# A change to a kernel

A Trainium2 kernel in Tile. Each change is traced through the code before it is run; then its result is given, and at the end why.

## The inputs

From the reference program:

~~~python
D_MODEL = 1024
BATCH = 1
SEQ = 512
DEPTH = 1
GRID_W = 64
CTX_LEN = 256
EPS = 1e-6
GLA_HEADS = 4
GLA_DK = D_MODEL // 2 // GLA_HEADS
GLA_DV = D_MODEL // GLA_HEADS
GLA_QK = GLA_HEADS * GLA_DK
GLA_V = GLA_HEADS * GLA_DV
GLA_RANK = 16
GLA_TAU = 16.0
GLA_CHUNK = 64
SSM_INNER = 2 * D_MODEL
SSM_HEADDIM = 64
SSM_HEADS = SSM_INNER // SSM_HEADDIM
SSM_GROUPS = 4
SSM_HPG = SSM_HEADS // SSM_GROUPS
SSM_STATE = 128
SSM_BC = SSM_GROUPS * SSM_STATE
SSM_CONV = 4
CONV_LEFT = 2
SSM_CONV_DIM = SSM_INNER + 2 * SSM_BC
SSM_CHUNK = 128
D_FF = ((8 * D_MODEL // 3 + 255) // 256) * 256
IN_WIDTHS = (GLA_QK, GLA_QK, GLA_V, GLA_V, GLA_RANK, GLA_RANK,
             SSM_INNER, SSM_INNER, SSM_BC, SSM_BC, SSM_HEADS, SSM_HEADS,
             D_MODEL, D_MODEL)
D_IN = sum(IN_WIDTHS)
_first_inputs = first_inputs
_narrow_inputs = first_inputs
DEPTH_2 = 2
HEAD_DIM = 64
A_GROUPS = 4
A_WIDTH = A_GROUPS * HEAD_DIM
A_CHUNK = 128
B_HEADS = 4
B_WIDTH = B_HEADS * HEAD_DIM
def setup_inputs(seed=0):
    out = dict(first_inputs(seed))
    for name, value in second_inputs(seed + 1).items():
        if name != "x":
            out[name + "_2"] = value
    return out
def setup_inputs(seed=0):
    import zlib
    import numpy as np
    out = dict(_drawn_inputs(seed))
    spreads = {}
    factors = {}
    for name, (base, spread) in spreads.items():
        noise = np.random.default_rng([zlib.crc32(name.encode()), seed]).standard_normal(out[name].shape)
        drawn = base * np.exp(spread * noise) if base else spread * noise
        out[name] = __import__('jax').numpy.asarray(drawn.astype(out[name].dtype))
    for name, factor in factors.items():
        out[name] = (out[name] * factor).astype(out[name].dtype)
    return out
~~~

## The kernel

This version passes the check below. Parts that the changes do not touch are left out, as marked.

~~~python
from contextlib import ExitStack, nullcontext
import numpy as np
import concourse.bass as bass
import concourse.tile as tile
from concourse import mybir
F32 = mybir.dt.float32
F32R = mybir.dt.float32r
BF = mybir.dt.bfloat16
I32 = mybir.dt.int32
AF = mybir.ActivationFunctionType
OP = mybir.AluOpType
PSUM = bass.MemoryType.PSUM
DRAM = bass.MemoryType.DRAM
P = 128
D = 1024
S = 512
CTX = 256
NK = D // P
FF = 2816
NF = FF // P
EPS = 1e-6
LN_EPS = 1e-5
ALPHA = 4.0 ** 0.25
_WIDTHS = [512, 512, 1024, 1024, 16, 16, 2048, 2048, 512, 512, 32, 32, 1024, 1024]
_NAMES = ["q", "k", "v", "r", "lrf", "lrb", "z", "xs", "bm", "cm", "dtf", "dtb", "ga", "gb"]
def _feat(w, nc=1):
    K, C = w.shape
    n = 128 * nc
    return np.ascontiguousarray(w.reshape(K // P, P, C // n, n).transpose(2, 1, 0, 3).reshape(C // n, P, K // P * n))
def _tok(w, kk, n):
    K, C = w.shape
    return np.ascontiguousarray(
        w.reshape(K // (P * kk), kk, P, C // n, n).transpose(3, 0, 2, 1, 4).reshape(C // n, K // (P * kk), P, kk * n))
def _col(v):
    return np.asarray(v).reshape(-1, P).T
def _pad(a, rows):
    a = np.asarray(a)
    return np.concatenate([a, np.zeros((rows - a.shape[0],) + a.shape[1:], a.dtype)], 0)
class _Pack:
    def __init__(self):
        self.at, self.parts, self.n = {}, [], 0
    def add(self, name, a):
        a = np.ascontiguousarray(a, dtype=np.float32)
        assert a.shape[0] == P and a.ndim == 2, (name, a.shape)
        self.at[name] = (self.n, a.shape[1])
        self.parts.append(a)
        self.n += a.shape[1]
def prep(x):
    A = {}
    g = {k: np.asarray(v) for k, v in x.items()}
    w_in = g["w_in"][0]
    off, at = 0, {}
    for n, w in zip(_NAMES, _WIDTHS):
        at[n] = (off, w)
        off += w
    def cols(n, a=0, b=None):
        o, w = at[n]
        return w_in[:, o + a:o + (w if b is None else b)]
# ... lines 59 to 175 left out
    def __init__(self, *t):
        self.t = t
    def __getitem__(self, i):
        return self.t[i // 2][:, (i % 2) * 256:(i % 2) * 256 + 256]
def build(tc, I, out, at, dbg=None, stop=None):
    nc = tc.nc
    V, SC, G, PE = nc.vector, nc.scalar, nc.gpsimd, nc.tensor
    M_, A_, S_ = OP.mult, OP.add, OP.subtract
    es = ExitStack()
    cp = es.enter_context(tc.tile_pool(name="cp", bufs=1))
    wp = es.enter_context(tc.tile_pool(name="wp", bufs=3))
    dp = es.enter_context(tc.tile_pool(name="dp", bufs=1, space=DRAM))
    cnt = [0]
    pools = []
    def nm(s):
        cnt[0] += 1
        return f"{s}_{cnt[0]}"
    class phase:
        def __init__(self, name):
            self.name = name
        def __enter__(self):
            self.es = ExitStack()
            pools.append(self.es.enter_context(tc.tile_pool(name=self.name, bufs=1)))
            return pools[-1]
        def __exit__(self, *a):
            pools.pop()
            return self.es.__exit__(*a)
    pending, last, recent = {}, {}, [None]
    nosync = mybir.DependencyInfo(mybir.DependencyClass.NoSync, mybir.DependencyReason.DATA)
    def new(pool, shape, dt, tag, bufs):
        t = pool.tile(shape, dt, tag=tag, bufs=bufs, name=nm(tag))
        pending[t.tensor.name] = (id(pool), tag)
        return t
    def note(o, ins):
        key = pending.pop(o.tensor.name, None)
        if key is not None:
            if key in last:
                tc.add_manual_dep(ins.ins, last[key].name, nosync, reason="slot order")
            last[key] = ins.ins
        recent[0] = ins.ins.name
        return ins
    def T(shape, tag, bufs=1, dt=F32, pool=None):
        return new(pool or pools[-1], shape, dt, tag, bufs)
    def W(tag, bufs=1, n=512, pool=None):
        return T([P, n], tag, bufs, F32, pool)
    banks = []
    class psum:
        def __init__(self, **tags):
            self.tags = tags
            assert sum(tags.values()) <= 8
        def __enter__(self):
            self.es = ExitStack()
            self.pool = self.es.enter_context(tc.tile_pool(name=nm("ps"), bufs=1, space=PSUM))
            banks.append(self)
        def __exit__(self, *a):
            banks.pop()
            return self.es.__exit__(*a)
    def PS(tag="sm"):
        return new(banks[-1].pool, [P, 512], F32, tag, banks[-1].tags[tag])
    def act(o, i, f, bias=0.0, scale=1.0, acc=None):
        ins = SC.activation(o, i, f, bias=bias, scale=scale, **({"accum_out": acc} if acc is not None else {}))
        note(o, ins)
        if acc is not None:
            note(acc, ins)
    def copy(o, i, scale=1.0):
        note(o, SC.activation(o, i, AF.Copy, scale=scale))
    def tt(o, a, b, op, e=V):
        note(o, e.tensor_tensor(o, a, b, op=op))
    def ts(o, a, s1, s2, op0, op1=None, e=V):
        if op1 is None:
            note(o, e.tensor_scalar(o, a, s1, None, op0=op0))
        else:
            note(o, e.tensor_scalar(o, a, s1, s2, op0=op0, op1=op1))
    def stt(o, a, s, b, op0, op1, e=V):
        note(o, e.scalar_tensor_tensor(o, a, s, b, op0=op0, op1=op1))
    def mm(o, l, r, st, sp):
        return note(o, PE.matmul(o, l, r, start=st, stop=sp))
    def load(o, i):
        return note(o, nc.sync.dma_start(o, i))
    def memset(o, v):
        return note(o, V.memset(o, v))
    def recip(o, i):
        note(o, V.reciprocal(o, i))
    def scan(o, d0, d1):
        note(o, V.tensor_tensor_scan(o, d0, d1, 0.0, op0=M_, op1=A_))
    C = cp.tile([P, I["cols"].shape[1]], F32, name="C")
    load(C, I["cols"])
    KC = cp.tile([P, I["consts"].shape[1]], F32, name="KC")
    def col(n, a=0, b=None):
        o, w = at[1][n]
        return C[:, o + a:o + (w if b is None else b)]
    def con(n):
        o, w = at[3][n]
        return KC[:, o:o + w]
    ones_b = cp.tile([P, 2], BF, name="ones_b")
    memset(ones_b, 1.0)
    mhalf = cp.tile([P, 1], F32, name="mhalf")
    memset(mhalf, -0.5)
    def rsq(a):
        tt(a, a, mhalf.to_broadcast(list(a.shape)), OP.pow, e=G)
    ident = con("ident")
    def tr(o, i):
        p = i.shape[0]
        note(o, PE.transpose(o, i, ident[:p, :p]))
    def wload(src, n=1024):
        raw = new(wp, [P, n], F32, "wr", 3)
        i = load(raw, src)
        if late[0]:
            tc.add_manual_dep(i.ins, late[0], nosync, reason="not before")
        return raw
    late = [None]
    spare = [False]
    def feed(src, n=1024, soon=True, gate=None, e=V):
        with tc.high_priority() if soon else nullcontext():
            raw = wload(src, n)
            if gate is not None:
                r2 = raw.rearrange("p (k c) -> p k c", k=2)
                tt(r2, r2, gate[:, None, :].to_broadcast([P, 2, 512]), M_, e=G)
            hi = new(wp, [P, n], F32R, "wh", 4)
            lo = new(wp, [P, n], F32R, "wl", 4)
            if spare[0]:
                ts(hi, raw, 1.0, None, M_)
                tt(lo, raw, hi.bitcast(F32), S_, e=G)
            else:
                copy(hi, raw)
                tt(lo, raw, hi.bitcast(F32), S_, e=e)
        return hi, lo
    def split(src, hl):
        copy(hl[0], src)
        tt(hl[1], src, hl[0].bitcast(F32), S_)
    PACE = (3, 3, 3, 3, 5, 4, 4, 1)
    pace = []
    def mm3(o, L, R, st, sp):
        first = mm(o, L[0], R[0], st, False)
        if pace:
            tc.add_manual_dep(first.ins, pace.pop(0), nosync, reason="pace")
        mm(o, L[0], R[1], False, False)
        mm(o, L[1], R[0], False, sp)
    def tap(n, a):
        if dbg is not None and n in dbg:
            load(dbg[n], a)
    def c4(a, nch=4):
        return a.rearrange("p (c t) -> p c t", c=nch)
# ... lines 319 to 331 left out
    def row_T(rows, k):
        p = PS()
        for t in range(len(rows)):
            tr(p[:, t * P:(t + 1) * P], rows[t][k // 4][:, (k % 4) * P:(k % 4) * P + P])
        return p
    qp = es.enter_context(tc.tile_pool(name="qp", bufs=1))
    def cond_col(src, bias, cc, k0, plus, tag, as_row):
        r = None if as_row else qp.tile([P, NK], F32, name=tag)
        d = dp.tile([1, D], F32, name=tag + "d") if as_row else None
        sums, accs = [], []
        prev = recent[0]
        def late(i):
            tc.add_manual_dep(i.ins, prev, nosync, reason="not before")
        for j in range(2):
            acc = W("cacc", NC[0])
            accs.append(acc)
            late(memset(acc, 0.0))
            load(acc[0:1], bias[:, k0 + 512 * j:k0 + 512 * j + 512])
# ... lines 350 to 355 left out
            for i in range(2):
                copy(s2[:, i], acc)
                tt(s3 if i else acc, acc, s2[:, i], S_, e=G)
            sums.append([s2[:, 0], s2[:, 1], s3])
        yield None
        for j in range(2):
            p = PS("dtr" if "dtr" in banks[-1].tags else "o2")
            if as_row:
                for i, a in enumerate(sums[j]):
                    mm(p[0:1], ones_b[:, 0:1], a, i == 0, i == 2)
                copy(accs[j][0:1], p[0:1])
                load(d[:, 512 * j:512 * j + 512], accs[j][0:1])
                continue
            for k in range(4):
                for i, a in enumerate(sums[j]):
                    mm(p[:, k:k + 1], a[:, k * P:(k + 1) * P], ones_b[:, 0:1], i == 0, i == 2)
            ts(r[:, 4 * j:4 * j + 4], p[:, :4], plus, None, A_)
        yield d.to_broadcast([P, D]) if as_row else r
    def silu_cols(src, tag):
        c1, th = qp.tile([P, NK], F32, name=tag), qp.tile([P, NK], F32, name=tag + "t")
        act(th, src, AF.Tanh, scale=0.5)
        stt(th, th, 1.0, src, A_, M_)
        ts(c1, th, 0.5, None, M_)
        return [c1[:, k:k + 1] for k in range(NK)]
    def to_row(c, scale, name):
        p = PS("dtr")
        tr(p[:NK, :P], c)
        t = W("ar")[:NK, :P]
        copy(t, p[:NK, :P], scale=scale)
        d = dp.tile([NK, P], F32, name=name + "d")
        load(d, t)
        return d.rearrange("k p -> (k p)")[None, :].to_broadcast([P, D])
    def row(d, tag, bufs=1):
        r = W(tag, bufs, 1024)
        load(r, d)
        return r
    Cl = [qp.tile([P, I["cols0"].shape[1]], F32, name=f"C{l}") for l in range(2)]
    def lcol(l, n, a=0, b=None):
        o, w = at[2][n]
        return Cl[l][:, o + a:o + (w if b is None else b)]
    def cond_loads(b):
        prev, ws = recent[0], []
        for hf in range(2):
            ws.append(W("wa", 2, 2048))
            tc.add_manual_dep(load(ws[hf], I["wa"][b, hf]).ins, prev, nosync, reason="not before")
        return ws
    def cond_block(r, b, ws):
        pr = PS("dtr")
        for hf, w in enumerate(ws):
            for kk in range(4):
                mm(pr[32 * kk:32 * kk + 32], cs[:, 4 * hf + kk], w[:, kk * 512:kk * 512 + 512], hf == 0, hf == 1)
        t = W("ar")
        copy(t, pr)
        p = PS("dtr")
        for i in range(4):
            tr(p[:, i * P:(i + 1) * P], t[:, i * P:(i + 1) * P])
        note(r, V.tensor_reduce(r, p.rearrange("p (i a j) -> p i j a", i=4, a=4)[:, :, 0], axis=mybir.AxisListType.X, op=A_))
        stt(r, r, 1.0 if b in (4, 5) else 0.0, col("ba_r", 4 * b, 4 * b + 4), A_, A_)
    def conditions():
        ws = cond_loads(0)
        for i, n in enumerate(("g1", "sh2", "sc2", "g2")):
            r = qp.tile([P, NK], F32, name=f"m{n}-1")
# ... lines 418 to 425 left out
        for l in range(2):
            for i, n in enumerate(("sh1", "sc1", "g1", "sh2", "sc2", "g2")):
                for r in cond_col(I[f"w2a{l}"], I[f"b2a{l}"], cc2, 1024 * i, 1.0 if n[:2] == "sc" else 0.0, f"m{n}{l}",
                                  n[0] == "g"):
                    if r is not None:
                        mod[l, n] = r
                    yield
    mod = {}
    parts = conditions()
    NC = [2, 4]
    def more(n):
        for _ in range(n):
            next(parts, None)
    hs = ExitStack()
    pe1 = ExitStack()
    ap = es.enter_context(tc.tile_pool(name="ap", bufs=1))
    pe1.enter_context(psum(acc=4, dtr=1, sm=3))
    hp = hs.enter_context(tc.tile_pool(name="hp", bufs=1))
    cs = hp.tile([P, NK, 32], F32, name="cs")
    hT = [[T([P, S], "act", 25, F32R, ap) for i in range(2)] for k in range(NK)]
    RT = 1
    hC = []
    for k in range(NK):
        t = T([P, S], "act", 25, F32R, ap)
        hC.append([t[:, :CTX], t[:, CTX:]])
    with phase("start"):
        memset(cs, 0.0)
# ... lines 453 to 462 left out
        def wa_load(b, hf):
            wa[b, hf] = W("wa", 3, 2048)
            late[0] = load(wa[b, hf], I["wa1"][b, hf]).ins.name
        wa_load(0, 0)
        wa_load(0, 1)
        for name, n in (("x", S), ("ctx", CTX)):
# ... lines 469 to 471 left out
            if name == "x":
                load(KC, I["consts"])
                first = [feed(s_, soon=False) for s_ in (I["w_lr"], I["w_qk"][0, 0], I["w_qk"][0, 1])]
        for name, n in (("x", S), ("ctx", CTX)):
            for t in range(0, n // P, RT):
# ... lines 477 to 482 left out
        for b in range(4):
# ... lines 484 to 498 left out
            def c2(a):
                return a[:, ks][:, :, None].to_broadcast([P, 2, 2])
# ... lines 501 to 518 left out
            for k in (2 * b, 2 * b + 1):
                for n, w in enumerate(first):
                    w = [a[:, k * P:(k + 1) * P] for a in w]
                    for i, j in ((0, 0), (0, 1), (1, 0)):
                        st, sp = k == 0 and i + j == 0, k == NK - 1 and i == 1
                        mm(pl[n], w[i], hT[k][j], st, sp)
                        if n != 1:
                            o = 128 * n
                            mm(pc[:, o:o + CTX], w[i], hC[k][j], st and n == 0, sp and n == 2)
        pc = (pc[:, :CTX], None, pc[:, CTX:])
        for l in range(2):
            load(Cl[l], I[f"cols{l}"])
    cc2 = silu_cols(lcol(0, "c"), "cc2")
    def ftile(src, ctx=False):
        w_ = feed(src)
        pl = PS("acc")
        pc = PS("acc") if ctx else None
        for k in range(NK):
            w = [a[:, k * P:(k + 1) * P] for a in w_]
            for i, j in ((0, 0), (0, 1), (1, 0)):
                st, sp = k == 0 and i + j == 0, k == NK - 1 and i == 1
                mm(pl, w[i], hT[k][j], st, sp)
                if ctx:
                    mm(pc[:, :CTX], w[i], hC[k][j], st, sp)
        return pl, pc
    def ttile(srcs, ctx=False):
        pl = [PS("acc"), PS("acc")]
        pc = PS("acc") if ctx else None
        for u in range(2):
            w_ = feed(srcs[u])
            for t in range(6 if ctx else 4):
                o = (pl[t // 2] if t < 4 else pc)[:, (t % 2) * 256:(t % 2) * 256 + 256]
                for kk in range(4):
# ... lines 552 to 554 left out
                    mm3(o, [a[:, tok:tok + P] for a in h], [a[:, kk * 256:(kk + 1) * 256] for a in w_],
                        k == 0 and t % 2 == 0, k == NK - 1 and t % 2 == 1)
        return pl, pc
    R = 64
    sp_oa = dp.tile([NK, P, S], F32, name="sp_oa")
    sp_ob = dp.tile([2 * NK, P, S], F32, name="sp_ob")
    sp_ga = dp.tile([NK, P, S], F32, name="sp_ga")
    sp_gb = dp.tile([NK, P, S], F32, name="sp_gb")
    sp_yb = dp.tile([NK, P, S], F32, name="sp_yb")
    NE, NL = 2, 1
    NH = 1
    NG = 7
    MS = (1, 2, 2, 2)
    GT0 = (0, 0, 0, 0)
    GT1 = (2, 2, 2, 0)
    def gate_tile(src, dst):
        pg, _ = ftile(src)
        t = W("evd", NE, pool=hp)
        act(t, pg, AF.Tanh, scale=0.5)
        load(dst, t)
    def load_T(src):
        r = []
        for k in range(NK):
            t = W("evl", NL, pool=hp)
            load(t, src[k])
            hl = [T([P, S], "act", 25, F32R, ap) for _ in range(2)]
            split(t, hl)
            r.append(hl)
        return r
    def gemm_T(src, rhs, tag="acc"):
        w_ = feed(src)
        p = PS(tag)
        for k in range(NK):
            mm3(p, [a[:, k * P:(k + 1) * P] for a in w_], rhs[k], k == 0, k == NK - 1)
        return p
    def spill(dst, p, tag="evs", bufs=1, scale=1.0):
        t = W(tag, bufs, pool=hp)
        copy(t, p, scale=scale)
        load(dst, t)
    def gla_B(h):
        a = T([P, 2 * (S + CTX)], "ga")
        parts = [(d, ctx, a[:, d * (S + CTX) + ctx * S:d * (S + CTX) + (S + CTX if ctx else S)])
                 for d in range(2) for ctx in (False, True)]
        m = []
        for d, ctx, v in parts:
# ... lines 600 to 603 left out
            act(v, p[:, :n], AF.Abs, bias=bias)
            m.append(T([P, n // P, 129], f"B{d}{int(ctx)}", 2))
            memset(m[-1][:, :, 0:1], 0.0)
            ts(m[-1][:, :, 1:129], c4(p[:, :n], n // P), bias, 0.0, A_, OP.min)
# ... lines 608 to 614 left out
        return m[0], m[2], m[1], m[3]
    def gla_dense(h, first=None):
        d = {}
        pq = first[0] if first else ftile(I["w_qk"][h, 0])[0]
        d["q"] = W("q", 2)
        copy(d["q"], pq, scale=float(P) ** -0.5)
        pk, pkc = first[1:] if first else ftile(I["w_qk"][h, 1], ctx=True)
        d["k"] = W("k", 2)
        copy(d["k"], pk)
# ... lines 624 to 630 left out
    def gla_gate(h, d):
        rp, _ = ttile(I["w_r"][h])
        d["g"] = _Rows(W("g0"), W("g1"))
        for i in range(2):
            t = d["g"].t[i]
            act(t, rp[i], AF.Tanh, scale=0.5)
            stt(t, t, 1.0, rp[i], A_, M_)
    def gla_scan(h, d):
# ... lines 639 to 647 left out
        def decayed(dirn, ctx):
            n, nch = (CTX, 2) if ctx else (S, 4)
            e = W("ex", 2)[:, :n]
            if dirn == 0:
                B = Cf if ctx else Bf
                tt(c4(e, nch), B[:, :, 128:129].to_broadcast([P, nch, P]), B[:, :, 1:129], S_)
                act(e, e, AF.Exp, scale=1 / 16)
            else:
                B = Cb if ctx else Bb
# ... lines 657 to 664 left out
        def state(kt, c, vv):
            p = PS()
            mm(p[:, :256], kt[:, c * P:(c + 1) * P], vv[c], True, True)
            return p[:, :256]
# ... lines 669 to 675 left out
        stt(Sb[3], u1, e128[:, 10:11], state(kt, 0, d["vc"]), M_, A_)
        kt = decayed(0, False)
        for c in range(3):
            stt(Sf[c + 1], Sf[c], e128[:, c:c + 1], state(kt, c, v), M_, A_)
        kt = decayed(1, False)
        for c in (3, 2, 1):
            stt(Sb[c - 1], Sb[c], e128[:, 4 + c:5 + c], state(kt, c, v), M_, A_)
# ... lines 683 to 690 left out
            def halves(a):
                return a.rearrange("p c (b w t) -> p c b w t", w=2, t=m)
# ... lines 693 to 720 left out
        on = _Rows(W("on0"), W("on1"))
        for hf in range(2):
            po = PS()
            for cc in range(2):
                c = 2 * hf + cc
                sl = slice(c * P, (c + 1) * P)
                o = po[:, cc * 256:(cc + 1) * 256]
                mm(o, att[:, sl], v[c], True, False)
                mm(o, qf[:, sl], Sf[c], False, False)
                mm(o, qb[:, sl], Sb[c], False, True)
            ss = T([P, 2], "ss", 2)
            for cc in range(2):
# ... lines 733 to 744 left out
    def ssd_steps():
# ... lines 746 to 749 left out
        for n, o, nch in ((S, 0, 4), (CTX, S, 2)):
# ... lines 751 to 782 left out
            if nch == 4:
# ... lines 784 to 789 left out
                for c2 in range(2):
                    pt = PS()
                    for cc in range(2):
                        for i, a_ in enumerate((X, d3, it, w)):
                            tr(pt[:, (cc * 4 + i) * R:(cc * 4 + i + 1) * R], a_[:, 2 * c2 + cc])
                    copy(TM[:, 2 * c2:2 * c2 + 2].rearrange("p a b c -> p (a b c)"), pt)
# ... lines 796 to 805 left out
    sp_A = dp.tile([R, 516], F32, name="sp_A")
    sp_e = dp.tile([R, 6], F32, name="sp_e")
    TM = hp.tile([P, 4, 4, R], F32, name="TM")
    TC = hp.tile([P, 2, R], F32, name="TC")
    EA = hp.tile([P, R, 6], F32, name="EA")
    dsk = hp.tile([P, 32], F32, name="dsk")
    cwh = hp.tile([P, 24, 4], F32, name="cwh")
    cbh = hp.tile([P, 24], F32, name="cbh")
    with phase("gla"):
# ... lines 815 to 835 left out
        load(rm, I["rm"])
        lv = {m: lvm[:, i] for i, m in enumerate((64, 32, 16, 8, 4, 2, 1))}
        ssd_steps()
        spare[0] = True
        B = gla_B(0)
        gates = iter([(I["w_ga"][j], sp_ga[j]) for j in range(NK)] + [(I["w_gb"][j], sp_gb[j]) for j in range(NG)])
        for h in range(4):
# ... lines 843 to 847 left out
            if h < 3:
                B = gla_B(h + 1)
# ... lines 850 to 852 left out
        for g_ in gates:
            gate_tile(*g_)
    spare[0] = False
    if stop == "gla":
        hs.close()
# ... lines 858 to 865 left out
    def hb(a, n=8):
        return a[:, :, None].to_broadcast([P, n, 64])
    def h8(a):
        return a.rearrange("p (h w) -> p h w", w=64)
# ... lines 870 to 882 left out
    def transposed(o, i, nch):
        pt = PS("dtr")
        for c in range(nch):
            tr(pt[:, c * P:(c + 1) * P], i[:, c * P:(c + 1) * P])
        copy(o, c4(pt[:, :nch * P], nch))
    def ssd_dense(g):
        d = {}
        U = I["w_bcx"][g]
# ... lines 891 to 925 left out
    def ssd_z(g, d):
        d["sz"] = T([P, 4, 512], "sz")
        for j in range(2):
            pl, _ = ttile(I["w_z"][2 * g + j])
            for b in range(2):
                th = W("th", 2)
                act(th, pl[b], AF.Tanh, scale=0.5)
                stt(d["sz"][:, 2 * b:2 * b + 2, j * 256:(j + 1) * 256], th.rearrange("p (t w) -> p t w", t=2), 1.0,
                    pl[b].rearrange("p (t w) -> p t w", t=2), A_, M_)
    def ssd_scan(g, d):
# ... lines 936 to 941 left out
        before = mL.bitcast(I32)[:, None, :].to_broadcast([P, 4, P])
        def step(c, rows, St, tag, bufs):
            w = W("w")
            tt(h8(w), h8(d["xh"][:, c]), hb(TM[:, c, 3, rows]), M_, e=G)
            p = PS()
            mm(p, d["bt"][:, c * P:(c + 1) * P], w, True, True)
            n = W(tag, bufs)
            tt(h8(n), h8(St), hb(EA[:, rows, c]), M_)
            tt(n, n, p, A_)
            return n
# ... lines 952 to 956 left out
        for c in range(4):
# ... lines 958 to 992 left out
                Sf = step(c, f8, Sf, "Sf", 2)
            ss = T([P, 1], "ss1", 2)
            sq = T([P, 512], "sq", 1, BF)
            act(sq, a1, AF.Square, acc=ss)
            ts(ss, ss, 1.0 / 512, 4 * EPS, M_, A_)
            rsq(ss)
            act(a1, a1, AF.Identity, scale=ss)
            ons.append(a1)
        for i in range(4):
            pt = PS()
            for c in range(4):
                tr(pt[:, c * P:(c + 1) * P], ons[c][:, i * P:(i + 1) * P])
            spill(sp_ob[4 * g + i], pt, scale=col("snw", 4 * g + i, 4 * g + i + 1))
    with phase("ssd"):
        mL = T([P, P], "mL")
        load(mL, I["mL"])
        for g in range(4):
            d = ssd_dense(g)
            if g == 0:
                for j in range(NG, NG + NH):
                    gate_tile(I["w_gb"][j], sp_gb[j])
            more(MS[g])
            ssd_z(g, d)
            ssd_scan(g, d)
        more(8 - sum(MS))
        for j in range(NG + NH, NK):
            gate_tile(I["w_gb"][j], sp_gb[j])
        oa = load_T(sp_oa)
        for j in range(NK):
            p = gemm_T(I["w_pa"][j], oa)
            t, u = W("evd", NE, pool=hp), W("evd", NE, pool=hp)
            load(t, sp_ga[j])
            stt(u, t, 1.0, p, A_, M_)
            load(sp_ga[j], u)
        ob = load_T(sp_ob[:NK])
        for j in range(NK):
            spill(sp_yb[j], gemm_T(I["w_pb"][0, j], ob), "evd", NE)
        ob = load_T(sp_ob[NK:])
    if stop == "ssd":
        hs.close()
        pe1.close()
        with phase("tap"):
            for i in range(16):
                t = W("t")
                load(t, sp_ob[i])
                tap(f"ob{i}", t)
        es.close()
        return
    hs.close()
    pe1.close()
    es.enter_context(psum(acc=2, sm=2, tp=1, o=1, ab=1, o2=1))
    bp = es.enter_context(tc.tile_pool(name="bp", bufs=1))
    pools.append(bp)
    B0, B1, B2 = ("tp", "o", "ab", "o2"), ("acc", "acc", "sm", "sm"), ("acc", "acc", "ab", "o2")
    def pair(tag="act"):
        return [T([P, S], tag, *((25, F32R, ap) if tag == "act" else (16, F32R, bp))) for _ in range(2)]
    def f32slot():
        return T([P, S], "act", 25, F32, ap)
    def aslot(dt):
        return T([P, S], "act", 25, dt, ap)
    def fslot(dt=F32):
        return T([P, S], "f", 8, dt)
    x = [[W("x", 8) for _ in range(2)] for _ in range(4)]
    K2 = T([P, I["consts2"].shape[1]], "K2")
    def con2(n):
        o, w = at[4][n]
        return K2[:, o:o + w]
    def tok(a, t):
        return [b[:, t * P:(t + 1) * P] for b in a]
    def gemm_R(src, lhs, use, tags, gate=None):
        nu = len(lhs) // 2
        for n in range(2):
            b = [PS(g) for g in tags[n]]
            for u in range(nu):
                w_ = feed(src[n, u], gate=None if gate is None else gate[:, n * 512:(n + 1) * 512])
                for t in range(4):
                    for kk in range(2):
                        mm3(b[t], lhs[2 * u + kk](t), [a[:, kk * 512:kk * 512 + 512] for a in w_],
                            u == 0 and kk == 0, u == nu - 1 and kk == 1)
            for t in range(4):
                use(t, n, b[t])
    def by_tok(pairs):
        return [lambda t, a=a: tok(a, t) for a in pairs]
    def add_gated(g, e=G):
        def use(t, n, p):
            u = W("gx", 2)
            tt(u, p, g[:, n * 512:(n + 1) * 512], M_)
            tt(x[t][n], x[t][n], u, A_, e=e)
        return use
    def add_scaled(g):
        def use(t, n, p):
            u = W("gx", 2)
            tt(u, p, g[:, n * 512:(n + 1) * 512], M_)
            stt(x[t][n], x[t][n], ALPHA, u, M_, A_)
        return use
    def plus(t, n, p):
        tt(x[t][n], x[t][n], p, A_)
    def plus_scaled(t, n, p):
        stt(x[t][n], x[t][n], ALPHA, p, M_, A_)
    def fold(g, b, sc, sh):
        s_ = T([P, NK], "fs")
        tt(s_, g, sc, M_)
        if b is None:
            return s_, sh
        t_ = T([P, NK], "ft")
        tt(t_, b, sc, M_)
        tt(t_, t_, sh, A_)
        return s_, t_
    def rms_rows(t, e=EPS):
        ss = T([P, 2], "ss2", 2)
        for j in range(2):
            sq = W("ro")
            act(sq, x[t][j], AF.Square, acc=ss[:, j:j + 1])
        rs = T([P, 1], "rs1", 2)
        tt(rs, ss[:, 0:1], ss[:, 1:2], A_)
        ts(rs, rs, 1.0 / D, e, M_, A_)
        rsq(rs)
        return rs
    def rms_first(t):
        rs = rms_rows(t)
        r = []
        for n in range(2):
            r.append(f32slot())
            ts(r[n], x[t][n], rs, None, M_)
        return r
    def rms_last(t):
        rs = rms_rows(t)
        for n in range(2):
            ts(x[t][n], x[t][n], rs, None, M_)
        return x[t]
    def ln_stats(t):
        st = T([P, 2, 6], "bst", 2)
        for n in range(2):
            note(st, V.bn_stats(st[:, n], x[t][n]))
        mv = T([P, 2], "bmv", 2)
        note(mv, V.bn_aggr(mv, st))
        rs = T([P, 1], "brs", 2)
        ts(rs, mv[:, 1:2], LN_EPS, None, A_)
        rsq(rs)
        return mv, rs
    def ln_rows(t):
        mv, rs = ln_stats(t)
        mr = T([P, 1], "bmr", 2)
        ts(mr, mv[:, 0:1], rs, -1.0, M_, M_)
        act(x[t][1], x[t][1], AF.Identity, bias=mr, scale=rs)
        ts(x[t][0], x[t][0], mv[:, 0:1], rs, S_, M_)
        return x[t]
    class Cat:
        def __init__(self, t):
            self.t = t
        def __getitem__(self, i):
            c = i[1]
            return self.t[c.start // 512][:, c.start % 512:c.start % 512 + c.stop - c.start]
    class First:
        def __init__(self, srcs, slot, n):
            self.srcs, self.slot, self.n = srcs, slot, n
        def load(self):
            self.w = []
            for i, s in enumerate(self.srcs):
                if i >= self.n:
                    self.w.append(feed(s, soon=False))
                    continue
                raw = wload(s)
                hl = [[self.slot(F32R) for _ in range(2)] for _ in range(2)]
                for j in range(2):
                    split(raw[:, j * 512:j * 512 + 512], [a[j] for a in hl])
                self.w.append([Cat(a) for a in hl])
        def half(self, hh, i):
            if i == 0:
                self.p = [PS(g) for g in ("acc", "acc", "sm")]
            for w_, p in zip(self.w, self.p):
                for k in range(NK):
                    o = slice(i * 256, i * 256 + 256)
                    mm3(p[:, o], [a[:, k * P:(k + 1) * P] for a in w_], [a[:, o] for a in hh[k]],
                        k == 0 and i == 0, k == NK - 1 and i == 1)
    def fold_tile(hh, rows, s_, t_, t, tags):
        o = slice(t * P, t * P + P)
        for i in range(2):
            p = PS(tags[i])
            for kk in range(4):
                tr(p[:, kk * P:(kk + 1) * P], rows[i][:, kk * P:(kk + 1) * P])
            u = W("gx", 2)
            for kk in range(4):
                k, c = 4 * i + kk, slice(kk * P, (kk + 1) * P)
                act(u[:, c], p[:, c], AF.Identity, bias=t_[:, k:k + 1], scale=s_[:, k:k + 1])
                split(u[:, c], [a[:, o] for a in hh[k]])
    def boundary(src, lhs, gate, norm, fs, tag, first, after=None):
        hh = [pair(tag) for _ in range(NK)] if fs else None
        if fs:
            fs = fs()
            first.load()
        nu = len(lhs(0)) // 2
        w_ = [[feed(src[n, u], gate=None if gate is None else gate[:, n * 512:(n + 1) * 512]) for u in range(nu)]
              for n in range(2)]
        tags = (("acc", "acc"), ("sm", "sm"), ("tp", "o"), ("ab", "o2"))
        for t in range(4):
            k_ = lhs(t // 2)
            for n in range(2):
                p = PS(tags[t][n])
                for u in range(nu):
                    for kk in range(2):
                        mm3(p, k_[2 * u + kk](t), [a[:, kk * 512:kk * 512 + 512] for a in w_[n][u]],
                            u == 0 and kk == 0, u == nu - 1 and kk == 1)
                plus(t, n, p)
            if t == 3 and fs:
                first.half(hh, 0)
            rows = norm(t)
            if fs:
                fold_tile(hh, rows, *fs, t, tags[t])
        if fs:
            first.half(hh, 1)
            if after:
                for t in range(4):
                    after(t)
        return hh
    def row_affine(gr, br):
        def use(t):
            for n in range(2):
                tt(x[t][n], x[t][n], gr[:, n * 512:(n + 1) * 512], M_)
                if br is not None:
                    tt(x[t][n], x[t][n], br[:, n * 512:(n + 1) * 512], A_)
        return use
    def bcast(src):
        r = W("row", 3, 1024)
        load(r, src)
        return r
    def ln_affine(l, which):
        return row_affine(bcast(I[f"{which}_g{l}"].to_broadcast([P, D])), bcast(I[f"{which}_b{l}"].to_broadcast([P, D])))
    def ffn(tile_, src, add0, add1, gate, cond, *rest, **kw):
        for i, (a, b) in enumerate(((0, 12), (12, 18), (18, 22))):
            gu = []
            for j in range(a, b):
                gu.append(tile_(j))
                if cond and j % 3 == 0 and j < 21:
                    more(2 if 0 < j < 18 else 1)
            if i < 2:
                gemm_R(src[:, a // 2:], by_tok(gu), add0 if i == 0 else add1, (B0, B1))
            else:
                return boundary(src[:, a // 2:], lambda i: by_tok(gu), gate, *rest, **kw)
    def dump(n=0):
        for t in range(4):
            for n in range(2):
                if dbg:
                    load(dbg["x1"][:, t, n * 512:(n + 1) * 512], x[t][n])
        es.close()
    mg = []
    for j in range(NK):
        p = gemm_T(I["w_pb"][1, j], ob, tag=("acc", "sm")[j % 2])
        ta, tb, ty = fslot(), fslot(), fslot()
        load(ta, sp_ga[j])
        load(tb, sp_gb[j])
        load(ty, sp_yb[j])
        tt(ty, ty, p, A_)
        stt(ty, tb, 1.0, ty, A_, M_)
        tt(ty, ty, ta, A_)
        mg.append(pair("act2"))
        split(ty, mg[-1])
    for t in range(4):
        for n in range(2):
            load(x[t][n], I["x"][t * P:(t + 1) * P, n * 512:(n + 1) * 512])
    g1 = bcast(mod[-1, "g1"])
    load(K2, I["consts2"])
    mg = by_tok(mg)
    gemm_R(I["w_out"], mg[:4], plus, (B0, B1), gate=g1)
    tt(mod[-1, "sc2"], mod[-1, "sc2"], col("n2w"), M_)
    first = First([I["w_g"][0], I["w_u"][0], I["w_g"][1]], fslot, 2)
    hh = boundary(I["w_out"][:, 2:], lambda i: mg[4:], g1, rms_first,
                  lambda: (mod[-1, "sc2"], mod[-1, "sh2"]), "act", first)
    def tiles(first, src_a, src_b, hh, j):
        r = []
        for i, s in enumerate((src_a[j], src_b[j])):
            r.append(first.p[2 * j + i] if 2 * j + i < 3 else gemm_T(s, hh, tag=("acc", "sm")[i]))
        return r
    def ffn1(j):
        pg, pu = tiles(first, I["w_g"], I["w_u"], hh, j)
        t = fslot()
        act(t, pg, AF.Tanh, scale=0.5)
        stt(t, t, 1.0, pg, A_, M_)
        tt(t, t, pu, M_)
        hl = pair("act" if 8 <= j < 12 or j >= 18 else "act2")
        split(t, hl)
        return hl
    g2 = bcast(mod[-1, "g2"])
    fnw = bcast(I["fnw"].to_broadcast([P, D]))
    def mixer_first(l):
        srcs = [I[f"w2c{l}"][i] for i in range(3)]
        return First(srcs, aslot, 3) if l else First(srcs, fslot, 2)
    nxt = mixer_first(0)
    hh = ffn(ffn1, I["w_dn"], add_gated(g2), add_gated(g2), g2, True, rms_last,
             lambda: fold(lcol(0, "fnw"), None, mod[0, "sc1"], mod[0, "sh1"]), "act2", nxt, row_affine(fnw, None))
    if stop == "b1":
        dump()
        return
    def g64(a):
        return a.rearrange("p (g w) -> p g w", w=64)
    def norm64(a, gg, bb):
        st = T([P, 16], "n64", 2)
        b8 = lambda x: x[:, :, None].to_broadcast([P, 8, 64])
        note(st, V.tensor_reduce(st[:, 0:8], g64(a), axis=mybir.AxisListType.X, op=A_))
        ts(st[:, 0:8], st[:, 0:8], 1.0 / 64, None, M_)
        tt(g64(a), g64(a), b8(st[:, 0:8]), S_)
        sq = W("ro")
        tt(sq, a, a, M_, e=G)
        V.tensor_reduce(st[:, 8:16], g64(sq), axis=mybir.AxisListType.X, op=A_)
        ts(st[:, 8:16], st[:, 8:16], 1.0 / 64, LN_EPS, M_, A_)
        rsq(st[:, 8:16])
        tt(g64(a), g64(a), b8(st[:, 8:16]), M_)
        a2 = a.rearrange("p (t w) -> p t w", t=2)
        tt(a2, a2, gg[:, None, :].to_broadcast([P, 2, 256]), M_)
        tt(a2, a2, bb[:, None, :].to_broadcast([P, 2, 256]), A_)
    def ttile2(srcs, hh):
        pl = [PS("acc"), PS("acc")]
        for u in range(2):
            w_ = feed(srcs[u])
            for kk in range(4):
                for t in (0, 2, 1, 3):
                    o = pl[t // 2][:, (t % 2) * 256:(t % 2) * 256 + 256]
                    k = 4 * u + kk
                    mm3(o, [a[:, t * P:(t + 1) * P] for a in hh[k]], [a[:, kk * 256:(kk + 1) * 256] for a in w_],
                        k == 0 and t % 2 == 0, k == NK - 1 and t % 2 == 1)
        return pl
    def layer(l, hh, first):
        w2 = {}
        for n in "kv":
            w2[n] = W("w2" + n, 1, P)
            load(w2[n], I[f"c2{n}{l}"])
        hid, kt = {}, {}
        for i, n in enumerate("kv"):
            kt[n] = f32slot()
            copy(kt[n], first.p[i])
        def compress(n):
            jb = W("row", 3, 1024).rearrange("p (j c) -> p j c", c=32)
            for hf in range(2):
                v = kt[n].rearrange("p (c j) -> p j c", j=16)[:, :, hf:hf + 31]
                ts(jb[:, 16 * hf:16 * hf + 16, 0:31], v, 1.0, None, M_)
            ts(jb[:, :, 31:32], lcol(l, "pos" + n)[:, :, None], 1.0, None, M_)
            ph = [PS("o"), PS("tp")]
            for q in range(2):
                w1 = wload(I[f"c1{n}{l}"][q])
                for j in range(16):
                    o = j % 4 * 32
                    for gi in range(2):
                        c = slice(gi * 64, gi * 64 + 64)
                        mm(ph[gi][o:o + 32, :64], jb[c, 16 * q + j], w1[c, j * 64:(j + 1) * 64], q == 0 and j < 4,
                           q == 1 and j >= 12)
                yield
            hr = W("cs", 1, 256)[:, :P]
            for gi in range(2):
                copy(hr[:, gi * 64:gi * 64 + 64], ph[gi][:, :64])
            ph = PS("o")
            tr(ph[:, :P], hr)
            hid[n] = T([P, 32], "hid" + n)
            note(hid[n], V.tensor_reduce(hid[n], ph[:, :P].rearrange("p (a c) -> p c a", a=4), axis=mybir.AxisListType.X, op=A_))
            hb_ = T([P, 1], "hb" + n)
            copy(hb_, hid[n][:, 31:32])
            act(hid[n], hid[n], AF.Gelu_apprx_tanh, bias=hb_)
            yield
        between = [s_ for n in "kv" for s_ in [compress(n)] * 3]
        half = [slice(0, 64), slice(64, 128)]
        qT, kT = [], []
        for i in range(6):
            p = gemm_T(I[f"w2c{l}"][2 + i], hh) if i else first.p[2]
            if i < 4:
                qT.append(f32slot())
                copy(qT[-1], p, scale=-0.125)
            else:
                kh = [T([P, S], "act", 25, F32R, ap) for _ in range(2)]
                kl = [T([P, S], "kl", 4, F32R) for _ in range(2)]
                for gi in range(2):
                    for o in (gi, 1 - gi):
                        copy(kh[gi][half[o]], p[half[gi]])
                    for o in (gi, 1 - gi):
                        tt(kl[gi][half[o]], p[half[gi]], kh[gi][half[gi]].bitcast(F32), S_)
                kT.append((kh, kl))
            next(between[i])
        p = PS("o")
        mm(p[:, :32], w2["k"], hid["k"], True, True)
        kcT = T([P, 64], "kcT")
        memset(kcT, 0.0)
        for gi in range(2):
            copy(kcT[half[gi], gi * 32:gi * 32 + 32], p[half[gi], :32], scale=-1.0)
        hr = W("cs", 1, 256)[:, :P]
        ts(hr.rearrange("p (r c) -> p r c", r=4), hid["v"][:, None, :].to_broadcast([P, 4, 32]), 1.0, None, M_)
        p = PS("o")
        mm(p[:, :P], hr, w2["v"], True, True)
        VB = T([P, 2, 4, 64], "VB")
        for gi in range(2):
            tt(VB[:, gi], p[:, None, gi * 64:gi * 64 + 64].to_broadcast([P, 4, 64]),
# ... lines 1381 to 1384 left out
        for u in range(4):
            w_ = feed(I[f"w2v{l}"][u], 560)
            for kk in range(2):
                for t in range(4):
                    k = 2 * u + kk
                    mm3(pl[t][:, :280], [a[:, t * P:(t + 1) * P] for a in hh[k]], [a[:, kk * 280:kk * 280 + 280] for a in w_],
                        k == 0, k == NK - 1)
        for t, p in enumerate(pl):
            act(gt[:, t], p[:, 256:280], AF.Tanh, scale=0.5)
            copy(vt[t], p[:, :256])
# ... lines 1395 to 1397 left out
        steps = []
        behind = None
        for t in range(4):
            y, behind = nsa(l, t, qT, kT, vt, gt, kcT, VB, steps, behind)
            yc.append(y)
        behind()
        for t in range(3):
            y = yc[t].pop()
            yc[t].extend(T([P, S], "act", 25, F32R, ap) for _ in range(2))
            copy(yc[t][0], y)
            tt(yc[t][1], y, yc[t][0].bitcast(F32), S_, e=G)
        pace.extend(s for i, s in enumerate(steps) for _ in range(PACE[i // 8]))
        *_, (ya, yb) = ab
        pace.clear()
        y2 = []
        for k in range(4):
            p = PS(("ab", "o2")[k % 2])
            for t in range(4):
                o = (t % 2) * 256 + (k % 2) * P
                tr(p[:, t * P:(t + 1) * P], (ya if k < 2 else yb)[t // 2][:, o:o + P])
            y2.append([fslot(F32R) for _ in range(2)])
            split(p, y2[-1])
        g1 = bcast(mod[l, "g1"])
        gemm_R(I[f"w2o{l}"], by_tok(y2), plus_scaled, (B2, B2), gate=g1)
        ycT = lambda i: [lambda t, k=k: tok(yc[t], k) for k in range(4)]
        up = I[f"w2u{l}"]
        first = First([up[0], up[NF], up[1]], aslot, 3)
        hh = boundary(I[f"w2o{l}"][:, 2:], ycT, g1, ln_rows,
                      lambda: fold(lcol(l, "ln1_g"), lcol(l, "ln1_b"), mod[l, "sc2"], mod[l, "sh2"]), "act2", first,
                      ln_affine(l, "ln1"))
        if stop == f"xl{l}":
            return None
        g2 = bcast(mod[l, "g2"])
        args = lambda j: ffn2(l, first, hh, j), I[f"w2d{l}"], add_scaled(g2), add_gated(g2), g2
        if l == 0:
            nxt = mixer_first(1)
# ... lines 1434 to 1437 left out
        def last_rows(t):
            mv, rs = ln_stats(t)
            for n in range(2):
                c = slice(n * 512, (n + 1) * 512)
                stt(x[t][n], x[t][n], mv[:, 0:1], rg[:, c], S_, M_)
                stt(x[t][n], x[t][n], rs, rb[:, c], M_, A_)
                load(out[t * P:(t + 1) * P, c], x[t][n])
        ffn(*args, False, last_rows, None, None, None)
    def nsa(l, t, qT, kT, vt, gt, kcT, VB, steps, behind):
        half = [slice(0, 64), slice(64, 128)]
        sl = slice(t * P, (t + 1) * P)
# ... lines 1449 to 1460 left out
        def weights(br, r0):
            es_ = {}
            for r in (r0, r0 + 1):
                for gi in range(2):
                    h = 4 * gi + r
                    p = PS()
                    kh, kl = kT[br]
                    s = mm(p[:, :n], qs[:, h], kh[gi][:, :n], True, False)
                    mm(p[:, :n], qs[:, h], kl[gi][:, :n], False, True)
                    steps.append(s.ins.name)
                    mx = T([P, 1], "smx", 3)
                    m = V.tensor_tensor_reduce(p[:, :n], p[:, :n], con2("NU")[:, S - n:], 1.0, 3e38, A_, OP.min, mx)
# ... lines 1473 to 1487 left out
        def values(br, r0, es_):
            for c in range(t + 1):
                p2 = PS(("tp", "sm")[c % 2])
                for gi in range(2):
                    for r in range(2):
                        tr(p2[:, (2 * gi + r) * P:(2 * gi + r + 1) * P], es_[gi, r0 + r][:, c * P:(c + 1) * P])
                eT = f32slot()
                copy(eT, p2)
                for gi in range(2):
                    o = br * P + 64 * gi
                    mm(po[half[gi], r0 * P:r0 * P + 256], vt[c][:, o:o + 64], eT[:, gi * 256:gi * 256 + 256], False,
                       br == 1 and r0 == 2 and c == t)
        def compressed():
            s3 = W("cs", 1, 256)
# ... lines 1502 to 1524 left out
            for r in range(4):
                for gi in range(2):
                    mm(po[half[gi], r * P:(r + 1) * P], VB[:, gi, r], pT[:, gi * P:(gi + 1) * P], r == 0, False)
        y = []
        w_ = weights(0, 0)
        if behind:
            behind()
        po = PS("o")
        compressed()
        for br, r0 in ((0, 2), (1, 0), (1, 2)):
            v_, w_ = w_, weights(br, r0)
            values(*v_)
        def rest():
            values(*w_)
            if t < 3:
                y.append(f32slot())
                copy(y[0], po)
            else:
                y.extend(T([P, S], "act", 25, F32R, ap) for _ in range(2))
                split(po, y)
        return y, rest
    def mixer_ab(l, hh):
        lnr = {}
        def lnrow(n):
            lnr[n] = W("lnr" + n[-1], 1, 256)
            load(lnr[n], I[f"{n}{l}"].to_broadcast([P, 256]))
# ... lines 1551 to 1556 left out
        ya, yb = [W("cw", 4) for _ in range(2)], [W("cw", 4) for _ in range(2)]
        for b, p in enumerate(ttile2(wab[0], hh)):
            ug = W("cacc", 2)
            act(ug, p, AF.Gelu_apprx_tanh)
# ... lines 1561 to 1565 left out
            tt(v4(ya[b]), v4(q), lcol(l, "bs")[:, None, :, None].to_broadcast([P, 2, 4, 64]), A_)
        for b, p in enumerate(ttile2(wab[1], hh)):
            ug = W("cacc", 2)
            act(ug, p, AF.Gelu_apprx_tanh)
# ... lines 1570 to 1574 left out
        def turned(p, b):
            t1, t2, ro = W("gx", 2), W("gx", 2), W("ro")
            for o, n in ((t1, "COS"), (t2, "SIN")):
                k = con2(n)[:, b * 64:b * 64 + 64].rearrange("p (t i) -> p t i", t=2)
                v3 = lambda a: a.rearrange("p (t h i) -> p t h i", t=2, i=32)
                tt(v3(o), v3(p), k[:, :, None, :].to_broadcast([P, 2, 8, 32]), M_)
            v1, v2, vo = [a.rearrange("p (h s i) -> p h s i", s=2, i=32) for a in (t1, t2, ro)]
            tt(vo[:, :, 0], v1[:, :, 0], v2[:, :, 1], S_)
            tt(vo[:, :, 1], v2[:, :, 0], v1[:, :, 1], A_)
            return ro
        def pairs(o, ro, scale):
            q = PS("ab")
            for i in range(4):
                tr(q[:, i * P:(i + 1) * P], ro[:, i * P:(i + 1) * P])
            copy(o, q, scale=scale)
        kT, kz, qT = [_Rows(fslot(), fslot()) for _ in range(3)]
        for b, p in enumerate(ttile2(wab[2], hh)):
            ro = turned(p, b)
            pairs(kT.t[b], ro, 0.125)
            v4 = lambda a: a.rearrange("p (t g w) -> p t g w", t=2, g=4)
            tt(v4(kz.t[b]), v4(ro), con2("ZE")[:, None, :, None].to_broadcast([P, 2, 4, 64]), M_)
        yield
        for b, p in enumerate(ttile2(wab[3], hh)):
            pairs(qT.t[b], turned(p, b), 1.0)
        yield
        state = None
        for b, p in enumerate(ttile2(wab[4], hh)):
            v = fslot()
            copy(v, p)
            po = PS("o2")
            for t in (2 * b, 2 * b + 1):
# ... lines 1606 to 1620 left out
                for i in range(2):
                    if t:
                        mm(po[:, o0 + i * P:o0 + (i + 1) * P], qx[:, i * P:(i + 1) * P], state[:, i],
                           t % 2 == 0 and i == 0, False)
                    for h in (2 * i, 2 * i + 1):
                        hs_ = slice(h * 64, h * 64 + 64)
                        mm(po[:, o0 + h * 64:o0 + h * 64 + 64], sc[:, h * P:(h + 1) * P], vv[:, hs_],
                           t == 0 and h == 0, t % 2 == 1 and h == 3)
                if t < 3:
                    pk = PS("ab")
# ... lines 1631 to 1640 left out
            norm64(yb[b], lnr["b_gn_g"], lnr["b_gn_b"])
        for b, p in enumerate(ttile2(wab[5], hh)):
            gs = W("cacc", 2)
            act(gs, p, AF.Tanh, scale=0.5)
            stt(gs, gs, 1.0, p, A_, M_)
            tt(yb[b], yb[b], gs, M_)
        yield ya, yb
    def ffn2(l, first, hh, j):
        r = []
        for i, (jj, p) in enumerate(zip((j, NF + j), tiles(first, I[f"w2u{l}"], I[f"w2u{l}"][NF:], hh, j))):
            a = fslot()
            cw = cwl[l][:, 3 * jj:3 * jj + 3]
            act(a, p, AF.Identity, bias=cbl[l][:, jj:jj + 1], scale=cw[:, 2:3])
            stt(a[:, 1:], p[:, :S - 1], cw[:, 1:2], a[:, 1:], M_, A_)
            stt(a[:, 2:], p[:, :S - 2], cw[:, 0:1], a[:, 2:], M_, A_)
            r.append(a)
        th = fslot()
        act(th, r[0], AF.Tanh)
# ... lines 1659 to 1664 left out
    for l in range(2):
        w, b = lcol(l, "cw"), lcol(l, "cb")
        ts(w[:, :3 * NF], w[:, :3 * NF], 0.5, None, M_)
        ts(b[:, :NF], b[:, :NF], 0.5, None, M_)
        cwl.append(w)
        cbl.append(b)
    for l in range(2):
        r = layer(l, hh, nxt)
# ... lines 1673 to 1679 left out
def kernel(**inputs):
    import concourse.bacc as _bacc
    from concourse.bass_utils import run_bass_kernel_spmd as _run
    arrays, at = prep(inputs)
    nc = _bacc.Bacc("TRN2", target_bir_lowering=False, num_devices=1, dynamic_dma_scratch_size=1024)
    feeds, I = {}, {}
    for name, a in arrays.items():
        feeds[f"in_{name}_dram"] = a
        I[name] = nc.dram_tensor(f"in_{name}_dram", a.shape, mybir.dt.from_np(a.dtype), kind="ExternalInput").ap()
    out = nc.dram_tensor("out_0_dram", (S, D), F32, kind="ExternalOutput").ap()
# ... lines 1690 to 1694 left out
~~~

## The check

Each version is built for the chip and then run in the instruction-level simulator with its race detector on. The run must end, and the outputs must be finite and agree with the reference within bounds. A version can fail by a data race, a semaphore race, a deadlock, NaN or inf, wrong values, a read of memory that it has not written, or a refusal by the build. The simulator fills memory that was never written with NaN and refuses most reads of bytes that still belong to an earlier tile. Tile gives a tile its slot at its first write; tiles of one tag take their slots in the order in which the code first writes them, while other ready work may be reordered; a deadlock over slots is found when the kernel is built.

## Change 1, to the kernel above

~~~diff
--- before.py
+++ after.py
@@ -1145,7 +1145,7 @@
             return self.t[c.start // 512][:, c.start % 512:c.start % 512 + c.stop - c.start]
     class First:
         def __init__(self, srcs, slot, n):
-            self.srcs, self.slot, self.n = srcs, slot, n
+            self.srcs, self.slot, self.n, self.w = srcs, slot, n, None
         def load(self):
             self.w = []
             for i, s in enumerate(self.srcs):
@@ -1180,21 +1180,27 @@
         hh = [pair(tag) for _ in range(NK)] if fs else None
         if fs:
             fs = fs()
-            first.load()
+            if first.n < 3 or not first.w:
+                first.load()
         nu = len(lhs(0)) // 2
         w_ = [[feed(src[n, u], gate=None if gate is None else gate[:, n * 512:(n + 1) * 512]) for u in range(nu)]
               for n in range(2)]
         tags = (("acc", "acc"), ("sm", "sm"), ("tp", "o"), ("ab", "o2"))
+        behind = None
         for t in range(4):
             k_ = lhs(t // 2)
             for n in range(2):
                 p = PS(tags[t][n])
+                if behind:
+                    pace.append(behind)
                 for u in range(nu):
                     for kk in range(2):
                         mm3(p, k_[2 * u + kk](t), [a[:, kk * 512:kk * 512 + 512] for a in w_[n][u]],
                             u == 0 and kk == 0, u == nu - 1 and kk == 1)
+                behind = recent[0]
                 plus(t, n, p)
             if t == 3 and fs:
+                pace.append(behind)
                 first.half(hh, 0)
             rows = norm(t)
             if fs:
@@ -1222,6 +1228,8 @@
         for i, (a, b) in enumerate(((0, 12), (12, 18), (18, 22))):
             gu = []
             for j in range(a, b):
+                if False and rest[3] and rest[3].n == 3:
+                    rest[3].load()
                 gu.append(tile_(j))
                 if cond and j % 3 == 0 and j < 21:
                     more(2 if 0 < j < 18 else 1)
~~~

### Trace

1. The hunks in order.
 - `First.__init__` also sets `self.w = None`.
 - `boundary` guards `first.load()` with `if first.n < 3 or not first.w`.
 - `boundary` gains `behind`. Before each (t, n) group the name of the previous group's last matmul goes into `pace`. At t == 3, `pace.append(behind)` also precedes `first.half(hh, 0)`. This touches ordering on TensorE only, with no new tile, bank or shape.
 - `ffn` gains `if False and ...`.

2. Does the load guard alter anything? `First.load` has only one live call site, because the `ffn` hunk begins with `False`, so `rest[3]` is never evaluated. Every `First` reaches its one boundary with `w` None, so the load happens as before. Where `fs` is None, `first` is not examined. Both hunks are inert.

3. Does `pace` carry the right names, and is it empty elsewhere? `mm3` pops one entry per call: `if pace: tc.add_manual_dep(first.ins, pace.pop(0), ...)`. `behind = recent[0]` is read right after the loop, when `note` has just stored the name of `mm(o, L[1], R[0], False, sp)`. `plus` overwrites `recent[0]` only afterwards. At t=0, n=0 `behind` is None and nothing is appended. Each later append is popped by the next `mm3`; the t=3 one is popped by the first `mm3` in `half`. The mixer's list ends with `pace.clear()`. So the bookkeeping holds, and the edges force group order (0,0),(0,1),(1,0),(1,1),…,(3,1) on TensorE.

4. What could that total order starve? PSUM first. The tags are acc/acc, sm/sm, tp/o, ab/o2: eight tiles on eight banks, each group with its own bank. `fold_tile` for t reuses t's tags after `plus(t, n, p)`. No bank wait crosses the new order.

5. Weight slots next. `feed` takes `new(wp, [P, n], F32R, "wh", 4)` and the same for "wl": four slots each. The first boundary is called with `First([I["w_g"][0], I["w_u"][0], I["w_g"][1]], fslot, 2)`. In `load`, i = 0 and 1 use `self.slot`, but i = 2 meets `i >= self.n` and runs `feed(s, soon=False)`, taking one wh and one wl. Then `nu = len(lhs(0)) // 2` with `mg[4:]`, four entries, so nu = 2, and `w_` makes 2 × 2 = 4 feeds. That is five live wh tiles on four slots. `note` chains first writes of a tag in code order, so the order is w[2], w_[0][0], w_[0][1], w_[1][0], then w_[1][1], which has to wait for a release.

6. Which of the four can be released?
 - w[2] is read in `first.half(hh, 0)` and again in `half(hh, 1)`, the second needing `hh` from t = 3, so it is held to the end.
 - w_[0][0] and w_[0][1] are read by the n = 0 group of every t, last at (3,0).
 - w_[1][0] is read by the n = 1 groups, last at (3,1).

7. How did the version before get through? Groups (0,0),(1,0),(2,0),(3,0) write acc, sm, tp, ab, each tile ahead of its n = 1 partner in its tag, or alone in it. They need only w_[0][*]. With no edge that puts an n = 0 group behind an n = 1 group the scheduler may run all four first, release w_[0][0] and w_[0][1], and give w_[1][1] a slot. So five on four closes there by reordering.

8. Now the same under the change. (0,0) runs. (0,1) starts: u = 0 reads w_[1][0], and u = 1 needs w_[1][1], which has no slot. (1,0)'s first matmul carries an edge to the last matmul of (0,1), so it cannot issue. Hence (3,0) never issues, w_[0][0] is never released, and w_[1][1] never gets its first write. Cycle: w_[1][1] write → release of w_[0][0] → (3,0) → (1,0) → (0,1) → w_[1][1]. Could `half` free w[2] first? Its first `mm3` carries the edge to (3,1), and it needs `hh` besides. No way out.

9. Could a NoSync edge be ignored? It still orders two instructions on one engine, and the kernel relies on such edges for "slot order". The boundaries with `First(..., aslot, 3)` make only four feeds and fit; `mixer_first(0)` also has n = 2 and would repeat the cycle.

10. Weighing: no added access, operand or memory is in doubt. The slot cycle at the first boundary is certain on every schedule and met while the kernel is built, before any value is computed. The forecast is a deadlock over the "wh"/"wl" slots.

Verdict before the run: it deadlocks (chance of passing: 4 in 100).

### Result

The version deadlocked.

~~~text
DeadlockException: Deadlock detected!
Tile kcT_3654_20257 (needed by I-20258, InstMemset from kernel.py::256) is waiting for a slot of tag 'kcT' of pool 'bp' (bufs=1); all of that tag's slots are held by kcT_2415_13564.
Tile lnrg_2794_15122 (needed by I-15123, InstDMACopy from kernel.py::254) is waiting for a slot of tag 'lnrg' of pool 'bp' (bufs=1); all of that tag's slots are held by lnrg_2761_14845.
Tile lnrb_2795_15125 (needed by I-15126, InstDMACopy from kernel.py::254) is waiting for a slot of tag 'lnrb' of pool 'bp' (bufs=1); all of that tag's slots are held by lnrb_2762_14847.
Tile w2k_3599_19892 (needed by I-19893, InstDMACopy from kernel.py::254) is waiting for a slot of tag 'w2k' of pool 'bp' (bufs=1); all of that tag's slots are held by w2k_2360_13199.
Tile w2v_3600_19894 (needed by I-19895, InstDMACopy from kernel.py::254) is waiting for a slot of tag 'w2v' of pool 'bp' (bufs=1); all of that tag's slots are held by w2v_2361_13201.
Tile cng_2523_13998 (needed by I-13999, InstTensorScalarPtr from kernel.py::248) is waiting for a slot of tag 'cng' of pool 'bp' (bufs=1); all of that tag's slots are held by cng_2456_13772.
Tile wr_1851_10144 (needed by I-10145, InstDMACopy from kernel.py::254) is waiting for a slot of tag 'wr' of pool 'wp' (bufs=3); all of that tag's slots are held by wr_1759_9517, wr_1840_10074, wr_1847_10113.
Tile wh_1760_9520 (needed by I-9522, InstActivation from kernel.py::241) is waiting for a slot of tag 'wh' of pool 'wp' (bufs=4); all of that tag's slots are held by wh_1748_9492, wh_1751_9499, wh_1754_9506, wh_1757_9513.
If the tiles on a line above must be live at the same time, raise bufs= for their tag or give some of them another tag.
  line 1698, in kernel: with tile.TileContext(nc, schedule_with_timeline_sim=True) as tc:
~~~

## Trying a fix

Step 8 found this: `wh_1760` is `w_[1][1]`; the four holders `wh_1748`, `wh_1751`, `wh_1754`, `wh_1757` are `w[2]` and the other boundary weights. Feeding `w[2]` after `w_` lets it take the slot that group (3,0) frees, keeping every pace edge, in both n = 2 boundaries.

~~~diff
--- before.py
+++ after.py
@@ -1181,9 +1181,9 @@
         if fs:
             fs = fs()
-            if first.n < 3 or not first.w:
-                first.load()
         nu = len(lhs(0)) // 2
         w_ = [[feed(src[n, u], gate=None if gate is None else gate[:, n * 512:(n + 1) * 512]) for u in range(nu)]
               for n in range(2)]
+        if fs and (first.n < 3 or not first.w):
+            first.load()
         tags = (("acc", "acc"), ("sm", "sm"), ("tp", "o"), ("ab", "o2"))
         behind = None
~~~

All four boundary weights now get slots before the paced groups. `w[2]` waits only for (3,0), while `half` runs after (3,1), so the cycle is gone with no added tile. The order of `wr` writes also changes at the `aslot` boundaries; their splits may wait for `act` slots, but no boundary weight waits behind them. A second slot cycle in left-out code or further on is the remaining risk, judged moderate. Chance of passing: 83 in 100.

The patched version passed the check.

The run confirms the slot cycle and the cure: the whole check passes, the second n = 2 boundary included, though the patched version was not run on a chip. Every pace edge stays. What is given up is the early place of `first.load()`: its raw loads now follow those of `w_` in the `wr` order, also at the `aslot` boundaries, where four feeds already fitted. The inert guard and the `ffn` hunk were not tested alone.

## Why change 1 failed

The deciding rule is that an ordering edge may not make the last reader of a slot's holder wait for a tile that still needs that slot; it comes from the code's `bufs` count and Tile's refusal. The same five feeds stood in the kernel before the change. Its only protection was that no edge put an n = 0 group behind an n = 1 group, so all n = 0 groups could run first and free their weights.

On a chip. The build stops while the instructions are being ordered, so no program exists and nothing reaches a chip.

The trace in hindsight. The real cause was reached. Step 5 decided it and steps 7 and 8 showed why free ordering had escaped and the new edges could not; these hold.

The result settles step 9's doubt: the NoSync edges do bind the ordering. Its remark that `mixer_first(0)` would repeat the cycle was not tested, since the failing build stopped earlier and the patched version moves the feed at both boundaries. The message names "wh" alone, so step 10's "wl" was not shown separately, though `feed` gives it the same count. The patched version passed with every edge kept, so the edges are at fault only together with the early fifth feed.

To carry over. When a change adds ordering edges between matmul groups, count the tiles of each weight tag live across them, including one fed early and held to the end. If that count exceeds `bufs`, check whether the old code lived only by running the groups in another order.
